# A change to a kernel

A Trainium2 kernel in raw Bass for eight cores. Each change is traced through the code before it is run; then its result is given, and at the end why.

## The inputs

From the reference program:

~~~python
D_MODEL = 1024
BATCH = 16
SEQ = 2048
DEPTH = 1
HEAD_DIM = 64
HEADS_PER_GROUP = 8
DILATED_GROUPS = ((128, 1), (512, 4), (2048, 16))
N_ATTN_HEADS = HEADS_PER_GROUP * len(DILATED_GROUPS)
ATTN_QKV_WIDTH = N_ATTN_HEADS * HEAD_DIM
ATTN_OUT_WIDTH = HEADS_PER_GROUP * HEAD_DIM
N_FOURIER_GROUPS = 4
FOURIER_GROUP_DIM = 128
FOURIER_WIDTH = N_FOURIER_GROUPS * FOURIER_GROUP_DIM
D_FF = 4 * D_MODEL
NUM_BUCKETS = 32
REL_MAX_DISTANCE = 1024
Q_OFF = 0
K_OFF = Q_OFF + ATTN_QKV_WIDTH
V_OFF = K_OFF + ATTN_QKV_WIDTH
F_OFF = V_OFF + ATTN_QKV_WIDTH
GA_OFF = F_OFF + FOURIER_WIDTH
GF_OFF = GA_OFF + D_MODEL
IN_WIDTH = GF_OFF + D_MODEL
DEEPNORM_ALPHA = (2 * DEPTH) ** 0.25
DEEPNORM_BETA = (8 * DEPTH) ** -0.25
LN_EPS = 1e-5
NEG_INF = -1e30
def setup_inputs(seed: int = 0) -> dict:
    key = jax.random.key(seed)
    ks = jax.random.split(key, 16)
    f32 = jnp.float32
    nrm = lambda k, shape, scale: jax.random.normal(k, shape, f32) * scale
    return {
        "x": nrm(ks[0], (BATCH, SEQ, D_MODEL), 1.0),
        "rel_bias": nrm(ks[1], (NUM_BUCKETS, N_ATTN_HEADS), 0.1),
        "w_in": nrm(ks[2], (DEPTH, D_MODEL, IN_WIDTH), D_MODEL ** -0.5),
        "w_fourier_out": nrm(ks[3], (DEPTH, FOURIER_WIDTH, D_MODEL), DEEPNORM_BETA * FOURIER_WIDTH ** -0.5),
        "w_attn_out": nrm(ks[4], (DEPTH, ATTN_OUT_WIDTH, D_MODEL), DEEPNORM_BETA * ATTN_OUT_WIDTH ** -0.5),
        "w_out": nrm(ks[5], (DEPTH, D_MODEL, D_MODEL), DEEPNORM_BETA * D_MODEL ** -0.5),
        "ln1_g": 1.0 + nrm(ks[6], (DEPTH, D_MODEL), 0.02),
        "ln1_b": nrm(ks[7], (DEPTH, D_MODEL), 0.02),
        "w_up": nrm(ks[8], (DEPTH, D_MODEL, D_FF), D_MODEL ** -0.5),
        "b_up": nrm(ks[9], (DEPTH, D_FF), 0.02),
        "w_down": nrm(ks[10], (DEPTH, D_FF, D_MODEL), DEEPNORM_BETA * D_FF ** -0.5),
        "b_down": nrm(ks[11], (DEPTH, D_MODEL), 0.02),
        "ln2_g": 1.0 + nrm(ks[12], (DEPTH, D_MODEL), 0.02),
        "ln2_b": nrm(ks[13], (DEPTH, D_MODEL), 0.02),
    }
~~~

## The kernel

This version passes the check below. Parts that the changes do not touch are left out, as marked.

~~~python
import numpy as np
import ml_dtypes
import concourse.bass as bass
import concourse.mybir as mybir
from concourse.bass_utils import run_bass_kernel_spmd
F32 = mybir.dt.float32
BF16 = mybir.dt.bfloat16
AF = mybir.ActivationFunctionType
ALU = mybir.AluOpType
NCORES = 8
S = 2048
D = 1024
NSEQ = 2
DFF = 4096
ALPHA = 2.0 ** 0.25
EPS = 1e-5
NEG = -30000.0
GROUPS = ((128, 1), (512, 4), (2048, 16))
POOL_BYTES = 207 * 1024 + 768
TOT = 200704
class Res:
    __slots__ = ("name", "writers", "readers", "inherit", "excl")
    def __init__(self, name, inherit=(), excl=False):
        self.name = name
        self.excl = excl
        self.writers = []
        self.readers = []
        self.inherit = list(inherit)
class Op:
    __slots__ = ("eng", "fn", "deps", "dma", "sem", "val", "signal", "idx")
class KB:
    ENGS = ("pe", "act", "dve", "pool", "sp")
    def __init__(self, nc):
        self.nc = nc
        self.ops = {e: [] for e in self.ENGS}
        self.n = 0
        self.ndma = 0
        self.NDMASEM = 16
        self.nsw = 0
        self.dma_last = [None] * self.NDMASEM
        self.dma_cnt = [0] * self.NDMASEM
        self.out_dmas = []
    def op(self, eng, fn, reads=(), writes=(), dma=False, is_out=False, after=()):
        o = Op()
        o.eng, o.fn, o.dma, o.signal, o.idx = eng, fn, dma, False, self.n
        self.n += 1
        deps = list(after)
        for r in reads:
            deps += r.inherit
            deps += r.writers
            if r.excl:
                deps += [q for q in r.readers if q.eng != eng]
        for r in writes:
            deps += r.inherit
            deps += r.writers
            deps += r.readers
        if dma and eng == "pool":
            o.sem, o.val = ("sw", self.nsw), 16
            self.nsw += 1
            o.signal = True
        elif dma:
            j = self.ndma % self.NDMASEM
            self.ndma += 1
            if self.dma_last[j] is not None:
                deps.append(self.dma_last[j])
            self.dma_cnt[j] += 1
            o.sem, o.val = j, 16 * self.dma_cnt[j]
            self.dma_last[j] = o
            o.signal = True
        else:
            o.sem, o.val = None, None
        seen = set()
        o.deps = []
        for d in deps:
            if d.idx in seen or d is o:
                continue
            seen.add(d.idx)
            if d.eng == "pe" and eng == "pe" and not d.dma:
                continue
            o.deps.append(d)
            d.signal = True
        for r in reads:
            r.readers.append(o)
        for r in writes:
            r.writers = [o]
            r.readers = []
            r.inherit = []
        self.ops[eng].append(o)
        if is_out:
            self.out_dmas.append(o)
        return o
    def emit(self):
        nc = self.nc
        esem = {e: nc.alloc_semaphore("s_" + e) for e in self.ENGS}
        dsem = {j: nc.alloc_semaphore("d_%d" % j) for j in range(self.NDMASEM)}
        for j in range(self.nsw):
            dsem[("sw", j)] = nc.alloc_semaphore("w_%d" % j)
# ... lines 98 to 128 left out
            def _(eng):
                run("sp", eng)
            @block.scalar
            def _(eng):
                run("act", eng)
            @block.vector
            def _(eng):
                run("dve", eng)
            @block.gpsimd
            def _(eng):
                run("pool", eng)
            @block.tensor
            def _(eng):
                run("pe", eng)
class Mem:
    def __init__(self, nc):
        self.pool = nc.alloc_sbuf_tensor("pool", [128, POOL_BYTES // 4], F32)
        self.regions = []
    def at(self, name, start, nbytes, nres=1):
# ... lines 148 to 166 left out
        return rs
    def free(self, *names):
        for nm in names:
            hit = [reg for reg in self.regions if reg[4] == nm and reg[3]]
            assert len(hit) == 1, nm
            hit[0][3] = False
    def view(self, off, dtype, shape, parts=128, p0=0):
        n = 1
        for s_ in shape:
# ... lines 176 to 188 left out
def t5_buckets(rel):
    half = 16
    ret = np.where(rel > 0, half, 0)
    n = np.abs(rel)
    max_exact = half // 2
    n_f = np.maximum(n, 1).astype(np.float32)
    large = max_exact + (np.log(n_f / max_exact) / np.log(1024 / max_exact) * (half - max_exact)).astype(np.int32)
    large = np.minimum(large, half - 1)
    return (ret + np.where(n < max_exact, n, large)).astype(np.int32)
def build(debug=None, nseq=NSEQ):
    nc = bass.Bass("TRN2", target_bir_lowering=False)
    kb = KB(nc)
    mem = Mem(nc)
    def din(name, shape, dt=F32):
        return nc.dram_tensor(name, list(shape), dt, kind="ExternalInput").ap()
# ... lines 204 to 222 left out
    out_d = nc.dram_tensor("out", [NSEQ, S, D], F32, kind="ExternalOutput").ap()
    dbg_d = None
    if debug is not None:
        dbg_d = nc.dram_tensor("dbg", list(debug[1]), debug[2], kind="ExternalOutput").ap()
    banks = [nc.alloc_psum_tensor("bank%d" % i, [128, 512], F32) for i in range(8)]
    bres = [Res("bank%d" % i, excl=True) for i in range(8)]
    bank_free = list(range(8))
    def next_bank():
        i = bank_free.pop(0)
        return banks[i], bres[i]
    def bfree(br):
        i = bres.index(br)
        assert i not in bank_free
        bank_free.append(i)
    cur = [0]
    def const(name, dtype, shape, nres=1):
        n = 1
        for s_ in shape:
            n *= s_
        nb = (n * (4 if dtype == F32 else 2) + 31) // 32 * 32
        off = cur[0]
        cur[0] += nb
        return mem.view(off, dtype, shape), mem.at(name, off, nb, nres)
    identb, identb_r = const("identb", BF16, [128])
    ccsc, ccsc_r = const("ccsc", BF16, [128])
    alt, alt_r = const("alt", BF16, [2])
# ... lines 249 to 252 left out
    BASE = cur[0]
    assert BASE + TOT <= POOL_BYTES, BASE
    def place(s, name, dtype, shape, off, parts=128, nres=1):
        n = 1
        for s_ in shape:
            n *= s_
        nb = n * (4 if dtype == F32 else 2)
        assert off + nb <= TOT, name
        a = BASE + (off if s % 2 == 0 else TOT - off - nb)
        return mem.view(a, dtype, shape, parts), mem.at(name, a, nb, nres)
    def dma(eng, out, in_, reads=(), writes=(), is_out=False, after=()):
        return kb.op(eng, lambda e: e.dma_start(out=out, in_=in_), reads, writes, dma=True, is_out=is_out, after=after)
    dma("sp", identb, identb_d, writes=identb_r)
# ... lines 266 to 269 left out
    BUP = 40
    evac_rr = [0]
    def evac_copy(out, in_, reads, writes, scale=None, eng=None):
        if eng is None:
            eng = ("act", "dve")[evac_rr[0] % 2]
            evac_rr[0] += 1
        if eng == "act":
            if scale is None:
                return kb.op("act", lambda e: e.activation(out=out, in_=in_, func=AF.Copy), reads, writes)
            return kb.op("act", lambda e: e.activation(out=out, in_=in_, func=AF.Copy, scale=scale), reads, writes)
        if scale is None:
            return kb.op("dve", lambda e: e.tensor_copy(out=out, in_=in_), reads, writes)
        return kb.op("dve", lambda e: e.tensor_scalar(out=out, in0=in_, scalar1=scale, scalar2=None, op0=ALU.mult),
                     reads, writes)
    def mm(out, lhsT, rhs, start, stop, reads, writes, skip=False):
        if skip:
            return kb.op("pe", lambda e: e.matmul(out, lhsT, rhs, start=start, stop=stop, skip_group_check=True),
                         reads, writes)
        return kb.op("pe", lambda e: e.matmul(out, lhsT, rhs, start=start, stop=stop), reads, writes)
    class Ring:
        def __init__(self, n, nbuf, load):
            self.n, self.nbuf, self.load, self.nxt = n, nbuf, load, 0
        def need(self, k):
            lim = min(self.n - 1, k + self.nbuf - 1)
            while self.nxt <= lim:
                self.load(self.nxt, self.nxt % self.nbuf)
                self.nxt += 1
    wout_s = nc.dram_tensor("wout_s", [128, 8 * D], BF16).ap()
    wup_s = nc.dram_tensor("wup_s", [8, 128, 8 * 512], BF16).ap()
    wdn_s = nc.dram_tensor("wdn_s", [8, 128, 32 * 128], BF16).ap()
# ... lines 300 to 304 left out
    cast_jobs += [(wdn_s[i], wdn_d[i].rearrange("p c n -> p (c n)"), [wdn_sr[i]]) for i in range(8)]
    def emit_scratch_casts(n):
        for _ in range(n):
            if cast_jobs:
                o_, i_, r_ = cast_jobs.pop(0)
                dma("pool", o_, i_, writes=r_)
    den_s = nc.dram_tensor("den_s", [1, 2 * S], F32).ap()
    rden_s = nc.dram_tensor("rden_s", [1, 2 * S], F32).ap()
# ... lines 313 to 316 left out
    def finish_debug(ap, rs):
        dma("sp", dbg_d, ap, reads=rs, is_out=True)
        raise _Stop()
# ... lines 320 to 329 left out
        def load_x(tq, h0, h1, res):
            dma("pool", q.xT[:, :, tq * 512 + h0:tq * 512 + h1], xt_d[s, tq][:, :, h0:h1], after=q.gate, writes=res)
        def load_tab(k, b):
            n = 256 if pairs[k][1] == 2 else 1024
            dma("pool", q.tab[:, b, 0:n], tab_d[k][:, 0:n], after=q.gate, writes=[q.tab_r[b]])
# ... lines 335 to 349 left out
    if True:
        def run_seq(s):
# ... lines 352 to 356 left out
            def xr_of(tq):
                return [xT_r[0], xT_r[4]] if tq == 0 else [xT_r[tq]]
            Vs = [place(s, "V%d" % g, BF16, [16, 8, 65], 82944 + 16640 * g) for g in range(3)]
            def ones_col(g):
                kb.op("dve", lambda e: e.memset(Vs[g][0][:, :, :, 64:65], 1.0), writes=Vs[g][1])
# ... lines 362 to 372 left out
                            def ev(bk=bk, br=br, dc=dc):
                                v = bk[:, :].rearrange("p (j n) -> p j n", j=4)
                                evac_copy(wfc[:, dc, 0:256].rearrange("p (j n) -> p j n", j=4),
                                          v[:, :, 0:64], [br], [wfc_r[dc]], eng="act")
                                evac_copy(wfc[:, dc, 256:260].unsqueeze(2), v[:, :, 64:65], [br], [wfc_r[dc]],
                                          eng="act")
                                evac_copy(wfc[:, dc, 260:516].rearrange("p (j n) -> p j n", j=4)[:, :, 1:64],
                                          v[:, :, 65:128], [br], [wfc_r[dc]], eng="act")
                                bfree(br)
# ... lines 382 to 384 left out
            def v_chunk(g, d, nkc, c):
                for _ in v_chunk_steps(g, d, nkc, c, None):
                    pass
# ... lines 388 to 405 left out
                        def ev(bk=bk, br=br):
                            evac_copy(Vs[g][0][:, c, :, 0:64], bk[:, :].rearrange("p (h e) -> p h e", h=8), [br],
                                      Vs[g][1], eng=eng)
                            bfree(br)
# ... lines 410 to 428 left out
                        def ev(dst=dst, src=src, bk=bk, br=br, which=which):
                            evac_copy(dst, src, [br], [qk_r[wb * 2 + which]],
                                      scale=(0.125 if which == 0 else None), eng=eng)
                            bfree(br)
# ... lines 433 to 437 left out
            def run_late():
                for fn in late:
                    fn()
                late.clear()
# ... lines 442 to 453 left out
            def tab_exp(k):
                n = 256 if pairs[k][1] == 2 else 1024
                kb.op("act", lambda e: e.activation(out=tab[:, k % 3, 0:n], in_=tab[:, k % 3, 0:n], func=AF.Exp),
                      [tab_r[k % 3]], [tab_r[k % 3]])
# ... lines 458 to 464 left out
            PT_r = PTa_r + PTb_r
            rbc, rbc_r = place(s, "rbc", F32, [2, S], 165632, parts=64)
            rd, rd_r = place(s, "rd", F32, [32], 182016)
            if s > 0:
# ... lines 469 to 471 left out
            accs = [(acc0, acc0_r), None]
            def norm_dma(pp_):
                acc, acc_r = accs[pp_ % 2]
                dma("sp", den_s, acc[64:65, :, :].rearrange("o e t -> o (e t)"), reads=acc_r, writes=den_sr)
                dma("sp", rd, den_s.rearrange("o (p j) -> (o p) j", j=32), reads=den_sr, writes=rd_r)
            def norm_rec():
                kb.op("dve", lambda e: e.reciprocal(out=rd, in_=rd), rd_r, rd_r)
                dma("sp", rden_s.rearrange("o (p j) -> (o p) j", j=32), rd, reads=rd_r, writes=rden_sr)
                return dma("sp", rbc.rearrange("p e t -> p (e t)"), rden_s.to_broadcast([64, 2 * S]), reads=rden_sr, writes=rbc_r)
            def norm_mul(pp_, part=None):
                acc, acc_r = accs[pp_ % 2]
                attnT, attnT_r = attn_t
                for tq in range(4) if part is None else (part,):
                    for e2 in range(2):
                        cs = slice(tq * 512, (tq + 1) * 512)
                        kb.op("dve", (lambda cs, e2: lambda e: e.tensor_tensor(
                            out=attnT[64 * e2:64 * e2 + 64, pp_, cs], in0=acc[0:64, e2, cs], in1=rbc[:, e2, cs],
                            op=ALU.mult))(cs, e2), [acc_r[e2]] + rbc_r, [attnT_r[pp_ if pp_ < 3 else 3 + tq]])
            pt_cnt = [0]
            pending_norm = None
            def proj_steps(k, eng=None):
                wqk_ring.need(k)
                for which in range(2):
                    for tq in range(4):
                        for _ in proj_block(k, which, tq, eng):
                            yield
            def v_steps(g, eng=None):
                d = GROUPS[g][1]
                wv_ring.need(g)
                ones_col(g)
                for c in range(16):
                    for _ in v_chunk_steps(g, d, S // d // 128, c, eng):
                        yield
            H = S // 2
            def fold(c):
                b = c % 2
                lo = 1 if c == 0 else 0
                x0 = xT[:, :, 128 * c + lo:128 * c + 128]
                x1 = xT[:, :, S - 128 * c - lo:S - 128 * c - 128:-1]
                for eo, op in ((0, ALU.add), (1, ALU.subtract)):
                    kb.op("dve", (lambda b, lo, x0, x1, eo, op: lambda e: e.tensor_tensor(
                        out=xeo[:, b, eo, :, lo:128], in0=x0, in1=x1, op=op))(b, lo, x0, x1, eo, op),
                        xT_r, [xeo_r[b]])
                if c == 0:
                    kb.op("dve", lambda e: e.tensor_copy(out=xeo[:, 0, 0, :, 0:1], in_=xT[:, :, 0:1]), xT_r, [xeo_r[0]])
                    kb.op("dve", lambda e: e.memset(xeo[:, 0, 1, :, 0:1], 0.0), (), [xeo_r[0]])
            def ab_steps():
                for c in range(8):
                    for eo, n0, n1 in ((0, 0, 260), (1, 260, 516)):
                        if len(bank_free) < 2:
                            run_late()
                        bk, br = next_bank()
                        for dc in range(8):
                            mm(bk[:, 0:n1 - n0], xeo[:, c % 2, eo, dc, :], wfc[:, dc, n0:n1], dc == 0, dc == 7,
                               [xeo_r[c % 2], wfc_r[dc]], [br])
                            if dc == 7:
                                def ev(bk=bk, br=br, c=c, eo=eo, n0=n0, n1=n1):
                                    evac_copy(AB[:, c, n0:n1], bk[:, 0:n1 - n0], [br], [AB_r[2 * c + eo]], eng="act")
                                    bfree(br)
                                    if eo == 1 and c + 2 < 8:
                                        fold(c + 2)
                                late.append(ev)
                            yield
                bk, br = next_bank()
                a1024, a1024_r = fx["a1024"]
                for dc in range(8):
                    mm(bk[0:1, 0:260], xT[:, dc, H:H + 1], wfc[:, dc, 0:260], dc == 0, dc == 7, xT_r + [wfc_r[dc]], [br])
                    if dc == 7:
                        def ev2(bk=bk, br=br):
                            evac_copy(a1024, bk[0:1, 0:260], [br], a1024_r, eng="act")
                            bfree(br)
                        late.append(ev2)
                    yield
            def dense_for(k):
                if k < 2:
                    for _ in v_steps(k + 1, "act"):
                        yield
                if k + 1 < len(pairs):
                    for _ in proj_steps(k + 1, "act"):
                        yield
                if k == 11:
                    for _ in ab_steps():
                        yield
                if s == 0 and k in (2, 3):
                    for _ in range(16):
                        next(wfc_gen, None)
                        yield
            wfc_gen = wfc_steps() if s == 0 else iter(())
            fx = {}
            NDENSE = [192, 192] + [80 if s == 0 else 64] * 2 + [64] * 7 + [144]
            AB, AB_r = place(s, "AB", BF16, [8, 516], 182144, nres=16)
            xeo, xeo_r = place(s, "xeo", BF16, [2, 2, 8, 128], 190400, nres=2)
            for pair_i, (pp, g) in enumerate(pairs):
                if True:
                    win, d = GROUPS[g]
                    L = S // d
                    nkc = L // 128
                    wb = pair_i % 2
                    def make_head(e2, g=g, d=d, L=L, nkc=nkc, pp=pp, wb=wb, ts=pair_i % 3, fresh=pair_i % 3 == 0):
                        hg = 2 * pp + e2
                        b0 = 64 * e2
# ... lines 573 to 587 left out
                        def emit_qk(bi):
                            run_late()
                            bk, br = next_bank()
                            sbanks[bi] = (bk, br)
                            first = True
                            for (c, q0, w, j0, bank_i, bcol) in visits:
                                if bank_i != bi:
                                    continue
                                mm(bk[:, bcol:bcol + w], kT[:, c * 128:(c + 1) * 128], qT[:, q0:q0 + w],
                                   first, False, qkres, [br], skip=True)
                                first = False
                                yield
                        def emit_exp(bi, pb):
                            bk, br = sbanks.pop(bi)
                            vs = [v for v in visits if v[4] == bi]
# ... lines 603 to 627 left out
                        cur = [0, 0, None]
                        def emit_pv(bi, pb, pend):
                            for pc in pieces:
                                if pc[0] == bi:
                                    queue.append(pc + (pb,))
                            while cur[0] < 4:
# ... lines 634 to 670 left out
                                cur[1], cur[2] = 0, None
                        return nb, emit_qk, emit_exp, emit_pv
                    heads = [make_head(0), make_head(1)]
                    items = [(hd, bi) for bi in range(heads[0][0]) for hd in heads]
                    def qk_pair(ii):
                        gens = [it[0][1](it[1]) for it in items[ii:ii + 2]]
                        while gens:
                            for gn in list(gens):
                                if next(gn, 0) == 0:
                                    gens.remove(gn)
                    qk_pair(0)
                    dense = dense_for(pair_i)
                    per = NDENSE[pair_i] // len(items)
                    if pair_i >= 1:
                        emit_scratch_casts(1)
                    tab_ring.need(pair_i)
                    if pair_i == 10:
                        mem.free("V2")
                        fx["dft0"] = place(s, "dft0", BF16, [2, 8, 512], 116224, nres=2)
                    if pair_i == 11:
                        mem.free("V1", "acc0", "wqk")
                        fx["dft1"] = place(s, "dft1", BF16, [2, 8, 512], 99584, nres=2)
                        c1024, c1024_r = place(s, "c1024", BF16, [S], 149248, parts=1)
                        a1024, a1024_r = place(s, "a1024", BF16, [260], 153344, parts=1)
                        fx["a1024"] = (a1024, a1024_r)
                        dma("sp", c1024, c1024_d, writes=c1024_r)
                        wao, wao_r = place(s, "wao", BF16, [4, D], 65536)
                        dma("pool", wao, wao_d, writes=wao_r)
                    if pair_i >= 10:
                        tb, tb_r = fx["dft%d" % (pair_i - 10)]
                        for k in range(2):
                            dma("sp", tb[:, k], dft_d[pair_i - 10, k], writes=[tb_r[k]])
                    pend = []
                    last = None
                    for ii, it in enumerate(items):
                        pb = pt_cnt[0] % 5
                        pt_cnt[0] += 1
                        it[0][2](it[1], pb)
                        for fn in late:
                            fn()
                        late.clear()
                        for mfn in pend:
                            mfn()
                        pend = []
                        if ii == 4 and pair_i + 1 < len(pairs):
                            tab_exp(pair_i + 1)
                        if pending_norm is not None and pair_i % 3 == 0 and ii == len(items) - 2:
                            norm_rec()
                        if pending_norm is not None and pair_i % 3 == 1 and ii >= len(items) - 4:
                            norm_mul(pending_norm, ii - len(items) + 4)
                            if ii == len(items) - 1:
                                pending_norm = None
                        if pair_i == 10 and ii in (8, 10):
                            fold((ii - 8) // 2)
                        if ii % 2 == 0 and ii + 2 < len(items):
                            qk_pair(ii + 2)
                        for _ in range(per):
                            next(dense, None)
                        if last is not None:
                            last[0][0][3](last[0][1], last[1], pend)
                        last = (it, pb)
                    for _ in dense:
                        pass
# ... lines 734 to 739 left out
                    if s == 0 and pair_i == 3:
# ... lines 741 to 743 left out
                        attn_t = place(s, "attnT", BF16, [4, S], 49152, nres=7)
                    if pair_i == 2:
                        mem.free("wv")
                        accs[1] = place(s, "acc1", F32, [2, S], 32768, parts=65, nres=2)
                if pair_i % 3 == 2:
                    norm_dma(pp)
                    pending_norm = pp
            mem.free("tab", "PT", "PT2", "V0", "qk")
            attnT, attnT_r = attn_t
            wfo, wfo_r = place(s, "wfo", BF16, [4, D], 73728)
            wgs = [place(s, "wgA", BF16, [2, 8, 128], 145152, nres=2)]
            def load_wg(k, b):
                dma("pool", wgs[b][0], wg_d.rearrange("(a c) p k n -> c p a k n", a=2)[k], writes=wgs[b][1])
            load_wg(0, 0)
            psb, psb_r = place(s, "psb", F32, [4, 512], 132864, nres=4)
            nyq, nyq_r = place(s, "nyq", BF16, [S], 141056, parts=4, nres=2)
            reft, reft_r = place(s, "reft", BF16, [4, S], 81920, nres=8)
            AEr = AB_r[0::2]
            AOr = AB_r[1::2]
            msl = ((0, 128), (128, 256), (256, 260))
            for kt in range(2):
                k0 = kt * 512
                pb = [next_bank() for _ in range(3)]
                dftb, dftb_r = fx["dft%d" % kt]
                for c in range(8):
                    for m in range(3):
                        a, z = msl[m]
                        mm(pb[m][0][0:z - a, :], AB[:, c, a:z], dftb[:, 0, c, :], c == 0, False,
                           [AEr[c], dftb_r[0]], [pb[m][1]])
                for m in range(3):
                    a, z = msl[m]
                    mm(pb[m][0][0:z - a, :], a1024[0:1, a:z], c1024[0:1, k0:k0 + 512], False, True,
                       a1024_r + c1024_r, [pb[m][1]])
                if kt == 0:
                    bkh, brh = next_bank()
                    for c in range(9):
                        for m in range(3):
                            a, z = msl[m]
                            if c < 8:
                                mm(bkh[0:z - a, m:m + 1], AB[:, c, a:z], alt[:, 0:1], c == 0 and m == 0, False,
                                   [AEr[c]] + alt_r, [brh], skip=True)
                            else:
                                mm(bkh[0:z - a, m:m + 1], a1024[0:1, a:z], c1024[0:1, H:H + 1], False, True,
                                   a1024_r + c1024_r, [brh], skip=True)
                    evac_copy(nyq[:, H:H + 1], bkh[0:4, 2:3], [brh], [nyq_r[1]], eng="act")
                    for ch in range(4):
                        evac_copy(reft[:, ch, H:H + 1], bkh[:, ch % 2:ch % 2 + 1], [brh], [reft_r[2 * ch + 1]], eng="act")
                    bfree(brh)
                    dma("pool", wfo, wfo_d, after=[norm_rec()], writes=wfo_r)
                qb = [next_bank() for _ in range(2)]
                for c in range(8):
                    for m in range(2):
                        mm(qb[m][0][:, :], AB[:, c, 260 + 128 * m:388 + 128 * m], dftb[:, 1, c, :], c == 0, c == 7,
                           [AOr[c], dftb_r[1]], [qb[m][1]])
                bk, br = pb[2]
                lo = 1 if kt == 0 else 0
                mir = slice(S - k0 - lo, S - k0 - 512, -1)
                evac_copy(nyq[:, k0:k0 + 512], bk[0:4, :], [br], [nyq_r[kt]], eng="act")
                evac_copy(nyq[:, mir], bk[0:4, lo:512], [br], [nyq_r[kt]], eng="act")
                bfree(br)
                for m in range(2):
                    sb_ = 2 * kt + m
                    evac_copy(psb[:, sb_, :], pb[m][0][:, :], [pb[m][1]], [psb_r[sb_]], eng="act")
                    bfree(pb[m][1])
                for m in range(2):
                    sb_ = 2 * kt + m
                    for (ch, sgn, sgm) in ((m, ALU.add, ALU.subtract), (2 + m, ALU.subtract, ALU.add)):
                        kb.op("dve", (lambda ch, sgn, sb_, m, k0, qb: lambda e: e.tensor_tensor(
                            out=reft[:, ch, k0:k0 + 512], in0=psb[:, sb_, :], in1=qb[m][0][:, :], op=sgn))(
                            ch, sgn, sb_, m, k0, qb), [psb_r[sb_], qb[m][1]], [reft_r[2 * ch + kt]])
                        kb.op("dve", (lambda ch, sgm, sb_, m, mir, lo, qb: lambda e: e.tensor_tensor(
                            out=reft[:, ch, mir], in0=psb[:, sb_, lo:512], in1=qb[m][0][:, lo:512], op=sgm))(
                            ch, sgm, sb_, m, mir, lo, qb), [psb_r[sb_], qb[m][1]], [reft_r[2 * ch + kt]])
                    bfree(qb[m][1])
                for m in range(2):
                    for cs in ((slice(0, 512), slice(S - 510, S)) if kt == 0 else (slice(512, S - 510),)):
                        dma("sp", reft[0:128:64, 2 + m, cs], nyq[2 * m:2 * m + 2, cs], reads=nyq_r if kt else [nyq_r[0]],
                            writes=[reft_r[4 + 2 * m + kt]])
                if kt == 0:
                    norm_mul(pending_norm)
                    mem.free("acc1", "rbc", "rd")
            mem.free("xeo", "AB", "c1024", "a1024", "psb", "nyq", "dft0", "dft1")
            if debug is not None and debug[0] == "reft" and s == 0:
                finish_debug(reft, reft_r)
            mergedT, mergedT_r = place(s, "mergedT", BF16, [8, S], 167936, nres=11)
            wout, wout_r = place(s, "wout", BF16, [8, D], 151552)
            wup, wup_r = place(s, "wup", BF16, [2, 8, 512], 102400, nres=2)
            dma("sp", wout, wout_s, reads=wout_sr, writes=wout_r)
            wup_ring = Ring(32, 2, lambda k, b: dma("sp", wup[:, b], wup_s[k % 8], reads=[wup_sr[k % 8]],
                                                    writes=[wup_r[b]]))
            wup_ring.need(0)
# ... lines 835 to 844 left out
            def Rt(tq, sub):
                a_, r_ = Rs[tq % 2]
                return a_[:, sub, :], [r_[sub]]
# ... lines 848 to 853 left out
            def ln_half(src, sb, half, rs):
                kb.op("dve", lambda e: e.bn_stats(out=st[:, sb, half * 6:half * 6 + 6], in_=src), rs, [st_r[sb]])
            def ln_fin(sb):
                kb.op("dve", lambda e: e.bn_aggr(
                    out=st[:, sb, 12:14], in_=st[:, sb, 0:12].rearrange("p (a b) -> p a b", a=2)),
                    [st_r[sb]], [st_r[sb]])
                kb.op("dve", lambda e: e.tensor_scalar(
                    out=st[:, sb, 13:14], in0=st[:, sb, 13:14], scalar1=EPS, scalar2=None, op0=ALU.add),
                    [st_r[sb]], [st_r[sb]])
                kb.op("pool", lambda e: e.tensor_tensor(
                    out=st[:, sb, 14:15], in0=st[:, sb, 13:14], in1=mhalf[:, 0:1], op=ALU.pow),
                    [st_r[sb]] + mhalf_r, [st_r[sb]])
            def nbias(sb):
                kb.op("dve", lambda e: e.scalar_tensor_tensor(
                    out=st[:, sb, 15:16], in0=st[:, sb, 12:13], scalar=-1.0, in1=st[:, sb, 14:15],
                    op0=ALU.mult, op1=ALU.mult), [st_r[sb]], [st_r[sb]])
# ... lines 870 to 892 left out
            def ln1_h(tq, sub):
                R, Rr = Rt(tq, sub)
                sb = (tq % 2) * 4 + sub
                kb.op("dve", lambda e: e.scalar_tensor_tensor(
                    out=hb[:, sub, :], in0=R[:, :], scalar=st[:, sb, 14:15], in1=vb1, op0=ALU.mult, op1=ALU.add),
                    Rr + [st_r[sb]] + vb1_r, [hb_r[sub]])
            def ln1_R(tq, sub):
                R, Rr = Rt(tq, sub)
                sb = (tq % 2) * 4 + sub
                kb.op("act", lambda e: e.activation(
                    out=R[:, :], in_=R[:, :], func=AF.Copy, scale=st[:, sb, 14:15]), Rr + [st_r[sb]], Rr)
                kb.op("dve", lambda e: e.scalar_tensor_tensor(
                    out=R[:, :], in0=R[:, :], scalar=ALPHA, in1=vecb[:, VC], op0=ALU.mult, op1=ALU.add),
                    Rr + [vecb_r[VC]], Rr)
            def ln1_tr(tq, sub):
                bk, br = next_bank()
                bt = bk[:, :].bitcast(BF16).rearrange("p (c t) -> p c t", c=8)
                for dc in range(8):
                    kb.op("pe", (lambda dc: lambda e: e.transpose(
                        bt[:, dc, :], hb[:, sub, dc * 128:(dc + 1) * 128], identb))(dc), [hb_r[sub]] + identb_r, [br])
                evac_copy(h1T[:, :, sub * 128:(sub + 1) * 128], bt, [br], h1T_r, eng="act")
                bfree(br)
            def ln2_sub(tq, sub):
                ln2_stats(tq, sub)
                ln2_norm(tq, sub, 512)
            def ln2_stats(tq, sub):
                R, Rr = Rt(tq, sub)
                ln_half(R[:, 512:1024], 8 + sub, 1, Rr)
                ln_fin(8 + sub)
            def ln2_norm(tq, sub, w):
# ... lines 923 to 930 left out
                kb.op("dve", lambda e: e.scalar_tensor_tensor(
                    out=R[:, 0:w], in0=R[:, 0:w], scalar=st[:, 8 + sb, 14:15], in1=vecb[:, VB2, 0:w],
                    op0=ALU.mult, op1=ALU.add), [Rr[0], st_r[8 + sb], vecb_r[VB2]], Rr)
                kb.op("act", lambda e: e.activation(
                    out=R[:, w:1024], in_=R[:, w:1024], func=AF.Identity,
                    scale=st[:, 8 + sb, 14:15], bias=st[:, 8 + sb, 15:16]), [Rr[0], st_r[8 + sb]], Rr)
                kb.op("pool", lambda e: e.tensor_tensor(
                    out=R[:, w:1024], in0=R[:, w:1024], in1=vecb[:, VG2, w:1024], op=ALU.mult),
                    [Rr[0], vecb_r[VG2]], Rr)
                kb.op("pool", lambda e: e.tensor_tensor(
                    out=R[:, w:1024], in0=R[:, w:1024], in1=vecb[:, VB2, w:1024], op=ALU.add),
                    [Rr[0], vecb_r[VB2]], Rr)
                stores.append((lambda dst, srcap, rs: lambda: dma("sp", dst, srcap, reads=rs, is_out=True))(
                    out_d[s, tok, :], R[:, :], Rr))
            for dc in range(8):
                wg_ring.need(dc)
                emit_scratch_casts(1)
                wgt, wgt_r = wgs[dc % 2]
                if dc == 7:
                    mem.free("wgA")
                    Rs.append(place(s, "R0", F32, [4, D], 135168, nres=4))
                def gates(tq):
                    cs = slice(tq * 512, (tq + 1) * 512)
                    gbuf = (dc * 4 + tq) % 2
                    for af in range(2):
                        bk, br = next_bank()
                        for kc in range(8):
                            mm(bk[:, :], wgt[:, af, kc, :], xT[:, kc, cs], kc == 0, kc == 7,
                               xr_of(tq) + [wgt_r[af]], [br])
                        kb.op("act", (lambda bk, gbuf, af: lambda e: e.activation(
                            out=gts[:, gbuf, af, :], in_=bk[:, :], func=AF.Sigmoid))(bk, gbuf, af),
                            [br], [gts_r[gbuf * 2 + af]])
                        bfree(br)
# ... lines 964 to 1008 left out
            def load_vecb():
                for q in range(3):
                    dma("sp", vecb[:, q], vecb_d[:, 2 + q, :], writes=[vecb_r[q]])
                kb.op("dve", lambda e: e.scalar_tensor_tensor(
                    out=vecb[:, VC], in0=vb1, scalar=ALPHA, in1=vecb[:, VC], op0=ALU.mult, op1=ALU.add),
                    vb1_r + [vecb_r[VC]], [vecb_r[VC]])
            def up_fg(tq, fg):
                k = tq * 8 + fg
                wup_ring.need(k)
                ub = k % 2
                for j in range(4):
                    fc = fg * 4 + j
                    bk, br = next_bank()
                    for dc in range(8):
                        mm(bk[:, :], wup[:, ub, dc, j * 128:(j + 1) * 128], h1T[:, dc, :], dc == 0, dc == 7,
                           h1T_r + [wup_r[ub]], [br])
                    rb = fc % 2
                    kb.op("dve", (lambda bk, rb, fc: lambda e: e.tensor_scalar(
                        out=rr[:, rb, :], in0=bk[:, :], scalar1=pvec[:, BUP + fc:BUP + fc + 1], scalar2=0.0,
                        op0=ALU.add, op1=ALU.max))(bk, rb, fc), [br] + pvec_r, [rr_r[rb]])
                    bfree(br)
                    kb.op("act", (lambda rb, fc: lambda e: e.activation(
                        out=hidT[:, fc, :], in_=rr[:, rb, :], func=AF.Square))(rb, fc), [rr_r[rb]], [hidT_r[fc]])
# ... lines 1032 to 1064 left out
                def one(sub, fi):
                    fc = q * 8 + fi
                    bk, br = dbank[sub]
                    mm(bk[:, :], hidT[:, fc, sub * 128:(sub + 1) * 128], wdn[:, db, fi, :], fc == 0, fc == 31,
                       [hidT_r[fc], wdn_r[db]], [br])
# ... lines 1070 to 1089 left out
            def pull_next():
                if s + 1 < nseq:
                    nxt_q[s + 1].gate = [kb.ops["pe"][-1]]
                    nxt_q[s + 1].jobs.pop(0)()
# ... lines 1094 to 1103 left out
            load_vecb()
            for tq in range(4):
                for fg in range(8):
                    up_fg(tq, fg)
                    if tq == 0 and fg < 4:
                        ln1_R(0, fg)
                    if tq == 3 and fg == 4 and s + 1 == nseq:
                        wx, wx_r = place(s, "wdnx", BF16, [2, 8, 512], 184320, nres=2)
                        for q in range(2):
                            dma("sp", wx[:, q], wdn_s[4 + q], reads=[wdn_sr[4 + q]], writes=[wx_r[q]])
                            wdx.append((wx[:, q], wx_r[q]))
                    if tq > 0 and 2 <= fg < 6:
                        stores.pop(0)()
                    if tq > 0 and fg < 4:
                        ln2_sub(tq - 1, fg)
                    if tq == 3 and fg in (1, 3, 5, 7):
                        pull_next()
                for dc in range(8):
# ... lines 1122 to 1154 left out
def host_inputs(x, rel_bias, w_in, w_fourier_out, w_attn_out, w_out, ln1_g, ln1_b, w_up, b_up, w_down, b_down,
# ... lines 1156 to 1158 left out
    Q, K_, V_, F_, GA, GF = 0, 1536, 3072, 4608, 5120, 6144
    def tile_w(w):
        return np.ascontiguousarray(w.reshape(8, 128, -1).transpose(1, 0, 2))
# ... lines 1162 to 1183 left out
    for k in range(12):
        pp_ = k // 3
        g = k % 3 if pp_ < 3 else 2 - k % 3
        d = GROUPS[g][1]
        bk = t5_buckets(rel * d)
        for e2 in range(2):
# ... lines 1190 to 1192 left out
            else:
                tab[k, :, 512 * e2:512 * e2 + 512] = np.tile(t_, (1, 2))
    n = np.arange(S, dtype=np.int64)
    ang = 2.0 * np.pi * ((n[:, None] * n[None, :]) % S).astype(np.float64) / S
    cs = np.stack([np.cos(ang), np.sin(ang)]) / np.sqrt(S)
    c1024 = np.ascontiguousarray(cs[0, S // 2:S // 2 + 1, :]).astype(ml_dtypes.bfloat16)
    dft = cs[:, :S // 2, :S // 2].reshape(2, 8, 128, 2, 512).transpose(3, 0, 2, 1, 4)
    alt = np.repeat(cs[0, :128, S // 2:S // 2 + 1], 2, axis=1).astype(ml_dtypes.bfloat16)
# ... lines 1201 to 1206 left out
    def pp(v):
        return np.asarray(v, f32).reshape(-1, 128).T
# ... lines 1209 to 1215 left out
_CACHE = {}
# ... lines 1217 to 1237 left out
~~~

## The check

Each version is built for the chip and then run in the instruction-level simulator with its race detector on. The run must end, and the outputs must be finite and agree with the reference within bounds. A version can fail by a data race, a semaphore race, a deadlock, NaN or inf, wrong values, a read of memory that it has not written, or a refusal by the build. The simulator fills memory that was never written with NaN and refuses most reads of bytes that still belong to an earlier tile.

## Change 1, to the kernel above

~~~diff
--- before.py
+++ after.py
@@ -478,11 +478,13 @@
                 kb.op("dve", lambda e: e.reciprocal(out=rd, in_=rd), rd_r, rd_r)
                 dma("sp", rden_s.rearrange("o (p j) -> (o p) j", j=32), rd, reads=rd_r, writes=rden_sr)
                 return dma("sp", rbc.rearrange("p e t -> p (e t)"), rden_s.to_broadcast([64, 2 * S]), reads=rden_sr, writes=rbc_r)
-            def norm_mul(pp_, part=None):
+            def norm_mul(pp_, parts=range(8)):
                 acc, acc_r = accs[pp_ % 2]
                 attnT, attnT_r = attn_t
-                for tq in range(4) if part is None else (part,):
+                for tq in range(4):
                     for e2 in range(2):
+                        if 2 * tq + e2 not in parts:
+                            continue
                         cs = slice(tq * 512, (tq + 1) * 512)
                         kb.op("dve", (lambda cs, e2: lambda e: e.tensor_tensor(
                             out=attnT[64 * e2:64 * e2 + 64, pp_, cs], in0=acc[0:64, e2, cs], in1=rbc[:, e2, cs],
@@ -526,7 +528,10 @@
                                [xeo_r[c % 2], wfc_r[dc]], [br])
                             if dc == 7:
                                 def ev(bk=bk, br=br, c=c, eo=eo, n0=n0, n1=n1):
-                                    evac_copy(AB[:, c, n0:n1], bk[:, 0:n1 - n0], [br], [AB_r[2 * c + eo]], eng="act")
+                                    n2 = min(n1, 256) if eo == 0 else n1
+                                    evac_copy(AB[:, c, n0:n2], bk[:, 0:n2 - n0], [br], [AB_r[2 * c + eo]], eng="act")
+                                    if eo == 0:
+                                        evac_copy(ABn[:, c, 0:97:32], bk[:, 256:260], [br], [AB_r[2 * c]], eng="act")
                                     bfree(br)
                                     if eo == 1 and c + 2 < 8:
                                         fold(c + 2)
@@ -538,7 +543,8 @@
                     mm(bk[0:1, 0:260], xT[:, dc, H:H + 1], wfc[:, dc, 0:260], dc == 0, dc == 7, xT_r + [wfc_r[dc]], [br])
                     if dc == 7:
                         def ev2(bk=bk, br=br):
-                            evac_copy(a1024, bk[0:1, 0:260], [br], a1024_r, eng="act")
+                            evac_copy(a1024[:, 0:256], bk[0:1, 0:256], [br], a1024_r, eng="act")
+                            evac_copy(a1024[:, 256:353:32], bk[0:1, 256:260], [br], a1024_r, eng="act")
                             bfree(br)
                         late.append(ev2)
                     yield
@@ -681,7 +687,7 @@
                     qk_pair(0)
                     dense = dense_for(pair_i)
                     per = NDENSE[pair_i] // len(items)
-                    if pair_i >= 1:
+                    if 1 <= pair_i <= 8:
                         emit_scratch_casts(1)
                     tab_ring.need(pair_i)
                     if pair_i == 10:
@@ -691,7 +697,10 @@
                         mem.free("V1", "acc0", "wqk")
                         fx["dft1"] = place(s, "dft1", BF16, [2, 8, 512], 99584, nres=2)
                         c1024, c1024_r = place(s, "c1024", BF16, [S], 149248, parts=1)
-                        a1024, a1024_r = place(s, "a1024", BF16, [260], 153344, parts=1)
+                        a1024, a1024_r = place(s, "a1024", BF16, [384], 153344, parts=1)
+                        ABn, ABn_r = place(s, "ABn", BF16, [8, 128], 154112)
+                        kb.op("pool", lambda e: e.memset(a1024, 0.0), writes=a1024_r)
+                        kb.op("pool", lambda e: e.memset(ABn, 0.0), writes=ABn_r + AB_r[0::2])
                         fx["a1024"] = (a1024, a1024_r)
                         dma("sp", c1024, c1024_d, writes=c1024_r)
                         wao, wao_r = place(s, "wao", BF16, [4, D], 65536)
@@ -716,12 +725,16 @@
                             tab_exp(pair_i + 1)
                         if pending_norm is not None and pair_i % 3 == 0 and ii == len(items) - 2:
                             norm_rec()
-                        if pending_norm is not None and pair_i % 3 == 1 and ii >= len(items) - 4:
-                            norm_mul(pending_norm, ii - len(items) + 4)
-                            if ii == len(items) - 1:
-                                pending_norm = None
-                        if pair_i == 10 and ii in (8, 10):
-                            fold((ii - 8) // 2)
+                        if pending_norm is not None and pair_i % 3 == 1 and ii in (9, 11, 13, 15):
+                            norm_mul(pending_norm, [(ii - 9) // 2])
+                        if pending_norm is not None and pair_i % 3 == 2:
+                            nm = [1, 3, 5, 7] if pair_i == 11 else [0, 1, 2, 3]
+                            if ii in nm:
+                                norm_mul(pending_norm, [4 + nm.index(ii)])
+                                if ii == nm[-1]:
+                                    pending_norm = None
+                        if pair_i == 10 and ii in (2, 6):
+                            fold((ii - 2) // 4)
                         if ii % 2 == 0 and ii + 2 < len(items):
                             qk_pair(ii + 2)
                         for _ in range(per):
@@ -756,11 +769,12 @@
                 dma("pool", wgs[b][0], wg_d.rearrange("(a c) p k n -> c p a k n", a=2)[k], writes=wgs[b][1])
             load_wg(0, 0)
             psb, psb_r = place(s, "psb", F32, [4, 512], 132864, nres=4)
-            nyq, nyq_r = place(s, "nyq", BF16, [S], 141056, parts=4, nres=2)
             reft, reft_r = place(s, "reft", BF16, [4, S], 81920, nres=8)
             AEr = AB_r[0::2]
             AOr = AB_r[1::2]
-            msl = ((0, 128), (128, 256), (256, 260))
+            msl = ((0, 128), (128, 256), (256, 353))
+            def ABm(c, m):
+                return ABn[:, c, 0:97] if m == 2 else AB[:, c, 128 * m:128 * m + 128]
             for kt in range(2):
                 k0 = kt * 512
                 pb = [next_bank() for _ in range(3)]
@@ -768,7 +782,7 @@
                 for c in range(8):
                     for m in range(3):
                         a, z = msl[m]
-                        mm(pb[m][0][0:z - a, :], AB[:, c, a:z], dftb[:, 0, c, :], c == 0, False,
+                        mm(pb[m][0][0:z - a, :], ABm(c, m), dftb[:, 0, c, :], c == 0, False,
                            [AEr[c], dftb_r[0]], [pb[m][1]])
                 for m in range(3):
                     a, z = msl[m]
@@ -780,14 +794,16 @@
                         for m in range(3):
                             a, z = msl[m]
                             if c < 8:
-                                mm(bkh[0:z - a, m:m + 1], AB[:, c, a:z], alt[:, 0:1], c == 0 and m == 0, False,
+                                mm(bkh[0:z - a, m:m + 1], ABm(c, m), alt[:, 0:1], c == 0 and m == 0, False,
                                    [AEr[c]] + alt_r, [brh], skip=True)
                             else:
                                 mm(bkh[0:z - a, m:m + 1], a1024[0:1, a:z], c1024[0:1, H:H + 1], False, True,
                                    a1024_r + c1024_r, [brh], skip=True)
-                    evac_copy(nyq[:, H:H + 1], bkh[0:4, 2:3], [brh], [nyq_r[1]], eng="act")
                     for ch in range(4):
                         evac_copy(reft[:, ch, H:H + 1], bkh[:, ch % 2:ch % 2 + 1], [brh], [reft_r[2 * ch + 1]], eng="act")
+                    for i in range(4):
+                        evac_copy(reft[64 * (i % 2):64 * (i % 2) + 1, 2 + i // 2, H:H + 1], bkh[32 * i:32 * i + 1, 2:3],
+                                  [brh], [reft_r[5 + 2 * (i // 2)]], eng="act")
                     bfree(brh)
                     dma("pool", wfo, wfo_d, after=[norm_rec()], writes=wfo_r)
                 qb = [next_bank() for _ in range(2)]
@@ -795,34 +811,35 @@
                     for m in range(2):
                         mm(qb[m][0][:, :], AB[:, c, 260 + 128 * m:388 + 128 * m], dftb[:, 1, c, :], c == 0, c == 7,
                            [AOr[c], dftb_r[1]], [qb[m][1]])
-                bk, br = pb[2]
                 lo = 1 if kt == 0 else 0
                 mir = slice(S - k0 - lo, S - k0 - 512, -1)
-                evac_copy(nyq[:, k0:k0 + 512], bk[0:4, :], [br], [nyq_r[kt]], eng="act")
-                evac_copy(nyq[:, mir], bk[0:4, lo:512], [br], [nyq_r[kt]], eng="act")
-                bfree(br)
                 for m in range(2):
                     sb_ = 2 * kt + m
                     evac_copy(psb[:, sb_, :], pb[m][0][:, :], [pb[m][1]], [psb_r[sb_]], eng="act")
                     bfree(pb[m][1])
-                for m in range(2):
-                    sb_ = 2 * kt + m
-                    for (ch, sgn, sgm) in ((m, ALU.add, ALU.subtract), (2 + m, ALU.subtract, ALU.add)):
+                for up in range(2):
+                    sgn, sgm = ((ALU.add, ALU.subtract), (ALU.subtract, ALU.add))[up]
+                    for m in range(2):
+                        sb_ = 2 * kt + m
+                        ch = 2 * up + m
                         kb.op("dve", (lambda ch, sgn, sb_, m, k0, qb: lambda e: e.tensor_tensor(
                             out=reft[:, ch, k0:k0 + 512], in0=psb[:, sb_, :], in1=qb[m][0][:, :], op=sgn))(
                             ch, sgn, sb_, m, k0, qb), [psb_r[sb_], qb[m][1]], [reft_r[2 * ch + kt]])
                         kb.op("dve", (lambda ch, sgm, sb_, m, mir, lo, qb: lambda e: e.tensor_tensor(
                             out=reft[:, ch, mir], in0=psb[:, sb_, lo:512], in1=qb[m][0][:, lo:512], op=sgm))(
                             ch, sgm, sb_, m, mir, lo, qb), [psb_r[sb_], qb[m][1]], [reft_r[2 * ch + kt]])
-                    bfree(qb[m][1])
-                for m in range(2):
-                    for cs in ((slice(0, 512), slice(S - 510, S)) if kt == 0 else (slice(512, S - 510),)):
-                        dma("sp", reft[0:128:64, 2 + m, cs], nyq[2 * m:2 * m + 2, cs], reads=nyq_r if kt else [nyq_r[0]],
-                            writes=[reft_r[4 + 2 * m + kt]])
+                        if up == 0:
+                            for h in range(2):
+                                i = 2 * m + h
+                                evac_copy(psb[64 * h:64 * h + 1, sb_, :], pb[2][0][32 * i:32 * i + 1, :], [pb[2][1]],
+                                          [psb_r[sb_]], eng="act")
+                        else:
+                            bfree(qb[m][1])
+                bfree(pb[2][1])
                 if kt == 0:
                     norm_mul(pending_norm)
                     mem.free("acc1", "rbc", "rd")
-            mem.free("xeo", "AB", "c1024", "a1024", "psb", "nyq", "dft0", "dft1")
+            mem.free("xeo", "AB", "ABn", "c1024", "a1024", "psb", "dft0", "dft1")
             if debug is not None and debug[0] == "reft" and s == 0:
                 finish_debug(reft, reft_r)
             mergedT, mergedT_r = place(s, "mergedT", BF16, [8, S], 167936, nres=11)
@@ -944,7 +961,8 @@
                     out_d[s, tok, :], R[:, :], Rr))
             for dc in range(8):
                 wg_ring.need(dc)
-                emit_scratch_casts(1)
+                if dc > 0:
+                    emit_scratch_casts(1)
                 wgt, wgt_r = wgs[dc % 2]
                 if dc == 7:
                     mem.free("wgA")
@@ -1107,6 +1125,8 @@
                     up_fg(tq, fg)
                     if tq == 0 and fg < 4:
                         ln1_R(0, fg)
+                    if tq == 0 and fg in (0, 2):
+                        emit_scratch_casts(1)
                     if tq == 3 and fg == 4 and s + 1 == nseq:
                         wx, wx_r = place(s, "wdnx", BF16, [2, 8, 512], 184320, nres=2)
                         for q in range(2):
~~~

### Trace

1. The diff, hunk by hunk.
 - `norm_mul`: takes `parts` of 0..7, part = 2*tq + e2; reads acc and rbc, writes attnT.
 - `ev`, `ev2` in `ab_steps`: the four Nyquist columns go to `ABn[:, c, 0:97:32]` and to `a1024[:, 256:353:32]`.
 - Scratch casts: pairs 1 to 8 only; none at dc 0; two more at tq 0, fg 0 and 2.
 - Pair 11: a1024 grows to 384 elements; ABn (2048 bytes) at 154112; two Pool memsets.
 - Norm schedule: parts 0..3 in pairs with pair_i % 3 == 1, parts 4..7 in those with pair_i % 3 == 2; folds move to ii 2 and 6.
 - DFT phase: nyq is gone, `msl[2]` is 97 wide, row copies go into psb and reft, pb[2] is held longer, ABn is freed.

2. Item counts, since `ii in (9, 11, 13, 15)` must exist. A group 0 or 1 table has 512 columns per head made of a tiled 256, which points to visits of at most 256 columns, two to a bank. That gives 8 banks per head and 16 items. Group 2 has 128-column visits, 4 per bank: 4 banks, 8 items. `make_head` is partly left out, but the old `ii in (8, 10)` in pair 10, and NDENSE 192 = 16*8 + 64 steps, fit this. Pairs 4, 7, 10 are group 1: all four parts run. Pairs 5 and 8 are group 2: nm 0..3 exists. Pair 11 has g = 2 - 2 = 0: nm 1, 3, 5, 7 exists. Every part is issued once.

3. Which acc do parts 4..7 read, and is it still intact? `norm_dma(pp)` at the end of pair 8 sets pending_norm = 2. `norm_rec` runs in pair 9, and parts 0..3 in pair 10. Parts 4..7 run in pair 11 with pp_ = 2, so `accs[pp_ % 2]` is accs[0] = acc0. For pairs 5 and 8 the pending pp is 0 and 1 while the current pair writes the other acc, so those two are safe. Pair 11 starts with `mem.free("V1", "acc0", "wqk")`, before its item loop. In the old code the last norm part of pp 2 ran in pair 10, before that free. Now four reads of acc0 follow it.

4. Are acc0's bytes reused at pair 11? Its `place` is on an unprinted line, so the printed sizes must locate it.
 - V0, V1, V2 cover 82944 to 132864 (3 * 16640). dft1 at 99584 with 16384 bytes fits V1 exactly at its start.
 - wao at 65536 needs 4*1024*2 = 8192 bytes, ending at 73728; a double-buffered wqk of 2*2*8*128*2 = 8192 bytes fits that range.
 - rbc is 165632 to 182016; AB is 182144 to 190400; xeo is 190400 to 198592.
 - acc0 has the shape used in norm_dma, [2, S] F32 = 16384 bytes, like acc1. 165632 - 16384 = 149248, exactly where c1024 is placed. qk with its four 4096-byte slots fills 132864 to 149248.
 The three new tiles at pair 11 outside V1 and the wqk range are c1024 149248..153344, a1024 153344..154112 and ABn 154112..156160. Of the names freed there, only acc0 remains to give that space.

5. The overlap for s = 0, relative to acc0's start: c1024 0..4096 (partition 0), a1024 4096..4864 (partition 0), ABn 4864..6912 (all partitions). In acc0, e2 = 0 with tq = 2 is bytes 4096..6144, and with tq = 3 is 6144..8192. Part 4 (tq 2, e2 0), issued at ii = 1, reads `acc[0:64, 0, 1024:1536]` = 4096..6144. The Pool `memset(a1024, 0.0)` and `memset(ABn, 0.0)` write inside that range. Part 6 at ii = 5 meets ABn again. For s = 1 the layout is mirrored: c1024 falls on 12288..16384, which is e2 = 1, tq 2 and 3, and parts 5 and 7 read there.

6. Does anything order them? ABn and a1024 take over acc0's readers and writers known at their placement through `inherit`, so the memsets wait for the parts issued in pair 10. Part 4 is issued afterwards. Its deps come from `[acc_r[e2]] + rbc_r` as reads and attnT_r as write: acc0's Res knows nothing of ABn's writer, and the memset was recorded without knowing part 4. A roundabout path through ScalarE is conceivable: `ev` on Act writes AB_r[0], so it waits for the ABn memset. At ii = 1 that ev comes after this item's exp call and before part 4 in trace order, yet part 4 has no dep on ev, and the DVE work of that exp call precedes it. The printed lines give no wait from part 4 to Pool. The engines run independently unless a semaphore orders them, as the Trainium skill's architecture page states. The Pool write and the DVE read are therefore unordered; and if the memset lands first, part 4 multiplies zeros.

7. The psb rewrite. With up = 0, both ops read psb[sb_] for ch = m; then Act copies PSUM rows 0/32 or 64/96 onto psb rows 0 and 64, with psb_r as write, so it waits for those readers. With up = 1 the ops wait for the copies. Partition starts 0, 32, 64, 96 are quadrant starts, and Act may read PSUM and write SBUF. Row 0 and 64 of qb should be zero: channel m already relied on that, since it was never overwritten by nyq. It closes.

8. The padded Nyquist operand: ABn columns outside 0, 32, 64, 96 are zeroed by the memset that writes ABn_r and AB_r[0::2]; the ev copies write AB_r[2*c] after it, and the matmuls read AEr[c]. a1024's padding is ordered by a1024_r. M = 97 fits one bank's partitions. `Res` ordering covers these.

9. Banks in the kt loop: three pb, bkh freed before the two qb, so at most five held; pb[2] is freed after the up loop and the next kt takes three again. No shortage.

10. Casts: 8 in pairs 1..8, 7 at dc 1..7, 2 in the up phase = 17. The printed part gives 8 wdn jobs; 8 wup slices and one wout would make 17, but that list is partly left out. The wup and wdn reads carry wup_sr and wdn_sr as reads, so a job must be issued before its reader; the last two come at tq 0, fg 0 and 2, ahead of the down phase. No fault seen.

11. Folds in pair 10 at ii 2 and 6 write xeo, placed before the pair loop, and read xT; nothing moved under them.

12. Weighing: the pair 11 reads of acc0 after its space has been handed to a1024, ABn and c1024 are unordered against the Pool memsets on every schedule, and are met in the first sequence before any output. Lost values would also follow, but the detector should object to the unordered pair first. The one unprinted premise is acc0's address, which the byte sums fix closely. The forecast is a data race, with wrong values as the second possibility.

Verdict before the run: it fails with a data race (chance of passing: 4 in 100).

### Result

The version failed with a data race.

~~~text
RaceCondition: Single-core race (core 0)
READ(pool) without proper synchronization with prior op WRITE(pool) which is Pool instruction #46, but this READ is only synchronized with Pool instructions through #4.
Prior Instruction I-13597 :  PL Memset out=[dt.bfloat16@pool_set+81616:[[106368, 1], [1, 384]]] mode=Const constant=0  update:S[s_pool]++1
Current Instruction I-8891 : DVE TensorTensor out=[dt.bfloat16@pool_set+34640:[[106368, 64], [1, 512]]] in=[dt.float32@pool_set+40808:[[53184, 64], [1, 512]], dt.float32@pool_set+44904:[[53184, 64], [1, 512]]] op=AluOpType.mult  update:S[s_dve]++1
  Fil
~~~

## Trying a fix

Steps 3 to 6 found it. Memset #46 at bf16 element 81616 is a1024; the DVE multiply's input at fp32 element 40808 is part 4 of acc0, both byte 163232. The message is cut at "Fil". All acc0 reads must precede its free, so pair 10 must issue all eight parts.

~~~diff
--- before.py
+++ after.py
@@ -726,8 +726,12 @@
                         if pending_norm is not None and pair_i % 3 == 0 and ii == len(items) - 2:
                             norm_rec()
-                        if pending_norm is not None and pair_i % 3 == 1 and ii in (9, 11, 13, 15):
+                        if pending_norm is not None and pair_i == 10 and ii >= len(items) - 8:
+                            norm_mul(pending_norm, [ii - len(items) + 8])
+                            if ii == len(items) - 1:
+                                pending_norm = None
+                        elif pending_norm is not None and pair_i % 3 == 1 and ii in (9, 11, 13, 15):
                             norm_mul(pending_norm, [(ii - 9) // 2])
                         if pending_norm is not None and pair_i % 3 == 2:
-                            nm = [1, 3, 5, 7] if pair_i == 11 else [0, 1, 2, 3]
+                            nm = [0, 1, 2, 3]
                             if ii in nm:
                                 norm_mul(pending_norm, [4 + nm.index(ii)])
~~~

Parts 0 to 7 run at items 8 to 15 of pair 10, so acc0's recorded readers are inherited by c1024, a1024 and ABn, and their writers wait. Pairs 4, 5, 7 and 8 keep the split. Pair 11 finds pending_norm empty and sets it to 3 at its end. The item count of 16 fits the new schedule. The remaining risk is a hidden fault in the cast order, whose list is partly unprinted, or in the new PSUM row copies. Chance of passing: 86 in 100.

The patched version passed the check.

The pass confirms that issuing parts 0 to 7 at items 8 to 15 of pair 10 cures the race; the patched version was not run on a chip. It gives up pair 11's share of the last norm and the alternate-item spacing in pair 10. "so pair 10 must issue all eight parts" is too strong: parts 4 to 7 could also run in pair 11 before `mem.free`. The forecast's 16 items and the inherited readers lean on left-out lines.

## Why change 1 failed

The code's rule decides it: for a compute call that passes no `after`, as here, `op` takes deps only from the lists of each Res. acc0's Res never learns of the later tile's writer. Before the change, `norm_mul` issued its last part at the last item of pair 10, ahead of the free, so the new tiles could inherit those reads.

A chip could go wrong the same way: its engines synchronize only through semaphores (the Trainium skill's architecture page), so zeros could be read as acc0. Not run.

The trace in hindsight. Step 5 decided it, with step 3 naming the late reads and step 6 the missing wait. The message's address 163232 less the base 9888 (163232 less a1024's offset 153344) and the offset 4096 gives 149248, the acc0 start that step 4 inferred from byte sums.

The result settles acc0's placement and shows that the roundabout wait through ScalarE, which step 6 left conceivable, does not order the pair. Steps 2 (item counts), 4 (wqk and qk sizes), 7 (zero rows of qb) and 10 (job list) leaned on left-out lines; the patched version keeps the code of 7 and 10, and it passes. The sequence 1 overlap of c1024 with parts 5 and 7 recounts correctly, but the message does not show it; not run. Step 12 speaks too broadly of the pair 11 reads: in sequence 0 parts 5 and 7 (e2 = 1) share no byte with the two tiles that the memsets write. Part 6 comes at ii = 5, after ScalarE copies that wait for ABn's memset, so whether it is unordered too, or surely reads zeros, rests on left-out lines.

To carry over. When a change delays a reader to a later loop trip, find the `mem.free` of its buffer and check that the read is still issued before it; in this code a read issued after reuse gets no wait on the new tile's writer from the old tile's Res, so only some other dependency could order the two.
